# A change to a kernel

A Trainium2 kernel in raw Bass. Each change is traced through the code before it is run; then its result is given, and at the end why.

## The inputs

From the reference program:

~~~python
D_MODEL = 1024
BATCH = 1
SEQ = 1024
DEPTH = 1
DEC_BATCH = 8
DEC_SEQ = 4
PAST_LEN = 1024
PAGE_SIZE = 128
HEAD_DIM = 64
NSA_HEADS = 8
NSA_GROUPS = 2
NSA_HPG = NSA_HEADS // NSA_GROUPS
RET_HEADS = 4
RET_DK = 64
RET_DV = 64
MEM_HEADS = 4
N_MEM = 256
CMP_BLK = 32
CMP_STRIDE = 16
CMP_HID = 256
SLC_BLK = 64
N_SEL = 16
WINDOW = 512
Q_BLK = 128
RET_CHUNK = 128
N_EXPERTS = 32
TOP_K = 4
D_FF = 1024
SWIGLU_LIMIT = 7.0
SWIGLU_ALPHA = 1.702
MOE_BLK = 128
EPS = 1e-6
NEG = -1e30
BIG = 1e9
ROPE_BASE = 10000.0
SLC_RATIO = SLC_BLK // CMP_STRIDE
CMP_OVL = CMP_BLK // CMP_STRIDE - 1
NSA_Q_COLS = NSA_HEADS * HEAD_DIM
NSA_KV_COLS = 2 * NSA_GROUPS * HEAD_DIM
NSA_GATE_COLS = 3 * NSA_HEADS
RET_QK_COLS = RET_HEADS * RET_DK
RET_V_COLS = RET_HEADS * RET_DV
MEM_Q_COLS = MEM_HEADS * HEAD_DIM
SPLIT_SIZES = (NSA_Q_COLS, NSA_KV_COLS, NSA_KV_COLS, NSA_KV_COLS, NSA_GATE_COLS,
               RET_QK_COLS, RET_QK_COLS, RET_V_COLS, RET_V_COLS, MEM_Q_COLS)
~~~

The reference program's inputs, by name, type and shape:

~~~text
x_prompt: float32 [1, 1024, 1024]
x_sample: float32 [8, 4, 1024]
mem_prompt: float32 [1, 256, 1024]
cache_cmp_kv: float32 [1, 80, 128, 2, 2, 64]
cache_slc_kv: float32 [1, 80, 128, 2, 2, 64]
cache_win_kv: float32 [1, 8, 512, 2, 2, 64]
state_ret: float32 [1, 8, 4, 64, 64]
cache_mem_kv: float32 [1, 8, 256, 2, 4, 64]
page_table: int32 [8, 8]
norm1_g: float32 [1, 1024]
w_in: float32 [1, 1024, 2584]
q_norm_g: float32 [1, 64]
k_norm_cmp_g: float32 [1, 64]
k_norm_slc_g: float32 [1, 64]
k_norm_win_g: float32 [1, 64]
cmp_pe_k: float32 [1, 32, 64]
cmp_w1_k: float32 [1, 2048, 256]
cmp_w2_k: float32 [1, 256, 64]
cmp_pe_v: float32 [1, 32, 64]
cmp_w1_v: float32 [1, 2048, 256]
cmp_w2_v: float32 [1, 256, 64]
ret_norm_g: float32 [1, 64]
mem_norm_g: float32 [1, 1024]
w_mem_kv: float32 [1, 1024, 512]
mem_q_norm_g: float32 [1, 64]
mem_k_norm_g: float32 [1, 64]
w_out: float32 [1, 1024, 1024]
norm2_g: float32 [1, 1024]
w_router: float32 [1, 1024, 32]
b_router: float32 [1, 32]
w_up: float32 [1, 32, 1024, 2048]
b_up: float32 [1, 32, 2048]
w_down: float32 [1, 32, 1024, 1024]
b_down: float32 [1, 32, 1024]
~~~

## The kernel

This version passes the check below. Parts that the changes do not touch are left out, as marked.

~~~python
import concourse.bass as bass
from concourse import mybir
from contextlib import ExitStack
ALU = mybir.AluOpType
ACT = mybir.ActivationFunctionType
AX = mybir.AxisListType
F32 = mybir.dt.float32
BF16 = mybir.dt.bfloat16
I32 = mybir.dt.int32
P = 128
D = 1024
KC = D // P
S = 1024
PT = S // P
DB, QS = 8, 4
# ... lines 16 to 19 left out
G, HPG = 2, 4
# ... lines 21 to 28 left out
PAGES, PAGE = 8, 128
# ... lines 30 to 32 left out
NE, TOPK, FF = 32, 4, 1024
# ... lines 34 to 39 left out
NOB = max(min((T * TOPK - n) // OB, n * OB_MAX) for n in range(1, NE + 1))
# ... lines 41 to 79 left out
    for pair in range(2):
# ... lines 81 to 153 left out
def load_prompt(k, eng, r, semaphore):
    prompt = k.o["cmp_p"].rearrange("l b (t m r) k g d -> (l b m) t r (k g) d", m=P, r=2)
    rows_of = k.hid.rearrange("p (t a x) -> p t a x", t=4, a=4)
    for jt in range(4):
        eng.dma_start(rows_of[:, jt].rearrange("p a (r d) -> p r a d", r=2)[:, r], prompt[:, jt, r]).then_inc(semaphore[0], 16)
def phase_project(nc, k):
# ... lines 160 to 166 left out
    with ExitStack() as ctx:
        sb = lambda n, s, d=F32: ctx.enter_context(nc.sbuf_tensor(n, s, d))
        ps = lambda n, s, d=F32: ctx.enter_context(nc.psum_tensor(n, s, d))
# ... lines 170 to 217 left out
        def _(sp):
# ... lines 219 to 291 left out
        def _(pool):
# ... lines 293 to 312 left out
        def _(pe):
# ... lines 314 to 436 left out
        def _(act):
# ... lines 438 to 445 left out
            def evict_z(t):
# ... lines 447 to 451 left out
                for n, (c0, cn) in enumerate(slices(t)):
# ... lines 453 to 462 left out
                    nc.scalar.copy(zz[:R, c0:c0 + cn], zp[s % 2][:R, :cn]).then_inc(s_zev, 1)
# ... lines 464 to 470 left out
            def evict_sample():
# ... lines 472 to 478 left out
                for n in range(4):
                    nc.scalar.copy(zz[:SR, 512 * n:512 * n + 512], zp[0][32 * n:32 * n + 32, :]).then_inc(s_zev, 1)
# ... lines 481 to 503 left out
            def evict_post(t, step):
# ... lines 505 to 507 left out
                if step == 2:
                    act.wait_ge(s_pt, g + 1)
                    if t >= NT:
                        nc.scalar.copy(k.mkT[:, :, (t - NT) * P:(t - NT + 1) * P], pt[g % 2][:, 0:2, :]).then_inc(s_ptev, 1)
# ... lines 512 to 518 left out
                if step == 3 and t < NT:
                    act.wait_ge(s_pt, g + 3)
                    nc.scalar.copy(k.rT[:, 0:4, :R], pt[g % 2][:, :, :R]).then_inc(s_ptev, 1)
                    act.wait_ge(s_pt, g + 4)
                    nc.scalar.copy(k.rT[:, 4:6, :R], pt[(g + 1) % 2][:, 0:2, :R]).then_inc(s_ptev, 1)
# ... lines 524 to 537 left out
        def _(dve):
# ... lines 539 to 601 left out
            def retention(t):
# ... lines 603 to 606 left out
                for pair in range(2):
                    for a in range(2):
                        own = slice(64 * a, 64 * a + 64)
                        state = Rbd[pair][own, own]
                        ins = nc.vector.scalar_tensor_tensor(out=state, in0=state, scalar=C[own, at["decay"]][:, pair:pair + 1],
                                                             in1=oR[own, 256 + 64 * pair:320 + 64 * pair], op0=ALU.mult, op1=ALU.add)
# ... lines 613 to 635 left out
def phase_compress(nc, k):
    i, o, at, C, B = k.i, k.o, k.at, k.C, k.B
    SEQ = [("T", 0, 0), ("T", 0, 1), ("M", 0, 0), ("M", 0, 1), ("T", 1, 0), ("S", 0, 0), ("T", 1, 1), ("N", 0, 0),
           ("S", 0, 1), ("M", 1, 0), ("T", 2, 0), ("S", 1, 0), ("M", 1, 1), ("T", 2, 1), ("N", 1, 0), ("S", 1, 1),
           ("M", 2, 0), ("S", 2, 0), ("M", 2, 1), ("N", 2, 0), ("S", 2, 1)]
    with ExitStack() as ctx:
        sb = lambda n, s, d=F32: ctx.enter_context(nc.sbuf_tensor(n, s, d))
        ps = lambda n, s, d=F32: ctx.enter_context(nc.psum_tensor(n, s, d))
        sem = k.sem
        xT = [sb(f"x2T{j}", [P, 4, G, 512]) for j in range(2)]
# ... lines 646 to 671 left out
        s_t, s_te = sem("pairs_transposed"), [sem("pairs_evicted_dve"), sem("pairs_evicted_act")]
# ... lines 673 to 686 left out
        for op, gi, kv in SEQ:
            if op == "T":
                first_t[gi, kv] = nt_
                nt_ += SRC[gi][1] * G
            if op == "M":
# ... lines 692 to 695 left out
        nT = lambda gi: SRC[gi][1] * G
# ... lines 697 to 699 left out
        def _(sp):
# ... lines 701 to 709 left out
            for j, n in enumerate(("k", "v")):
# ... lines 711 to 718 left out
        def _(pool):
# ... lines 720 to 724 left out
        def _(act):
# ... lines 726 to 728 left out
            for op, gi, kv in SEQ:
                nb = SRC[gi][1]
                if op == "T":
                    for m in range(nT(gi)):
                        n = first_t[gi, kv] + m
                        if n % 2 == 1:
# ... lines 735 to 741 left out
                            nc.scalar.copy(by_phase(xT[kv][:, m // G, m % G, :]), in_order(tp[n % 3])).then_inc(s_te[1], 1)
# ... lines 743 to 749 left out
                if op == "M":
# ... lines 751 to 773 left out
        def _(pe):
            ident = C[:, at["ident"]]
            def retention():
# ... lines 777 to 779 left out
                for e in range(2):
                    pe.wait_ge(s_te[e], done_by(3, e))
# ... lines 782 to 798 left out
            for op, gi, kv in SEQ:
                b0, nb = SRC[gi]
                if op == "T":
# ... lines 802 to 808 left out
                    for m in range(nT(gi)):
                        n = first_t[gi, kv] + m
                        if n >= 3:
                            for e in range(2):
                                pe.wait_ge(s_te[e], done_by(n - 2, e))
                        for jt in range(4):
                            if gi != 1:
                                mm = nc.tensor.transpose(tp[n % 3][:, jt, :], x2_of[gi][m // G][:, jt, kv * G + m % G, :], ident)
                                continue
                            for r in range(2):
                                c0 = 256 * r + 64 * (kv * G + m % G)
                                mm = nc.tensor.matmul(tp[n % 3][64 * r:64 * r + 64, jt, :], k.x2_rows[m // G][:, jt, c0:c0 + 64], ident,
                                                      start=True, stop=True)
                        mm.then_inc(s_t, 1)
                if op == "M":
# ... lines 824 to 834 left out
                    for e in range(2):
                        pe.wait_ge(s_te[e], done_by(n_t, e))
                    for hh in range(2):
# ... lines 838 to 845 left out
                        if gi == 0 and hh == 0:
                            pe.wait_ge(s_bp, kv + 1)
                            for part in range(2):
                                mm = nc.tensor.matmul(bp[:, HID * kv + part:HID * kv + part + 1], sq_r[:, part * P:part * P + P], share[:],
# ... lines 850 to 853 left out
                if op == "S":
# ... lines 855 to 857 left out
                    h4 = lambda hh: hid[:, kv, hh, :nb * 126].rearrange("p (b g n) -> p g b n", g=G, n=NCMP)
                    if kv == 0:
# ... lines 860 to 862 left out
                        for g in range(G):
# ... lines 864 to 867 left out
                    else:
                        if gi >= 1:
                            pe.wait_ge(s_vc, gi)
                        for b in range(nb):
                            for g in range(G):
                                for hh in range(2):
                                    mm = nc.tensor.matmul(vcp[:NCMP, (b * G + g) * HD:(b * G + g + 1) * HD],
# ... lines 875 to 883 left out
        def _(dve):
# ... lines 885 to 906 left out
            def turned(gi, kv):
                for m in range(nT(gi)):
                    n = first_t[gi, kv] + m
                    if n % 2 == 0:
# ... lines 911 to 915 left out
                        nc.vector.tensor_copy(by_phase(xT[kv][:, m // G, m % G, :]), in_order(tp[n % 3])).then_inc(s_te[0], 1)
# ... lines 917 to 949 left out
            for op, gi, kv in SEQ:
# ... lines 951 to 954 left out
                if (op, gi, kv) == ("M", 2, 0):
                    normalise()
                if op == "T":
                    turned(gi, kv)
                if op == "M" and gi == 0:
# ... lines 960 to 981 left out
def phase_prompt(nc, k):
    i, o, at, C, B = k.i, k.o, k.at, k.C, k.B
    wide = lambda x: UNITS[x][1] >= 4 and UNITS[x][0] in ("L", "W")
    win = lambda qt: list(range(max(0, qt - 4), qt + 1))
    UNITS = []
    for qt in range(PT):
        UNITS.append(("C", qt, 0))
        for c in range(HPG):
            for kind in ("L", "W"):
                UNITS.append((kind, qt, c))
# ... lines 992 to 997 stand in the diff
            if not 0 <= y < len(UNITS) or x - y != (1 if UNITS[y][1] >= 4 else 2):
                continue
            kind, qt, c = UNITS[y]
            if kind in ("C", "M"):
                parts = [[0], [1]]
            else:
                tiles = list(enumerate(range(qt + 1) if kind == "L" else win(qt)))
                parts = [tiles[n:n + 2] for n in range(0, len(tiles), 2)]
            pending += [(y, part) for part in parts]
        room = DUE[UNITS[x][0]] if x < len(UNITS) and UNITS[x][1] >= 4 else len(pending)
        AT.append(list(range(len(STEPS), len(STEPS) + min(room, len(pending)))))
# ... lines 1009 to 1016 stand in the diff
        ex_by.append(n)
    banks = lambda x: (0, 1) if wide(x) else (x % 2,)
    with ExitStack() as ctx:
        sb = lambda n, s, d=F32: ctx.enter_context(nc.sbuf_tensor(n, s, d))
        ps = lambda n, s, d=F32: ctx.enter_context(nc.psum_tensor(n, s, d))
        sem = k.sem
        identb, causb, winb = sb("ident_b", [P, P], BF16), sb("causal_b", [P, P], BF16), sb("winlow_b", [P, P], BF16)
        cmpb = sb("cmpmask_b", [P, PT, NCMP], BF16)
        kcz = sb("kc_by_group", [P, 2 * NCMP])
        Pb = [sb(f"P{j}", [P, G, 1664]) for j in range(2)]
        spare = [t[:].rearrange("p t x -> p (t x)") for t in (k.rg, k.oret, k.rT)]
# ... lines 1028 to 1033 stand in the diff
        ptp = [ps(f"PTp{j}", [P, 512]) for j in range(2)]
        op = [ps(f"attn_out{j}", [P, 512]) for j in range(2)]
        s_m, s_sg = sem("masks_ready"), sem("gates_ready")
        s_sc, s_nm, s_ex, s_p = sem("scores_done"), sem("neg_max_ready"), sem("exp_done"), sem("p_scaled")
        s_t, s_te = sem("p_transposed"), sem("pT_evicted")
        s_rt, s_re = sem("ret_transposed"), sem("ret_evicted")
        s_pv, s_o = sem("value_step_done"), sem("attn_out_copied")
        s_dc, s_out, s_z = sem("prompt_dve_chain"), sem("ret_state_stored"), sem("zero_ready")
        s_qz = sem("queries_zeroed")
        pbuf = lambda qt, c: Pb[(HPG * qt + c) % 2]
        base = lambda kind: 0 if kind == "L" else 1024
        width = lambda kind, qt: P * (qt + 1 if kind == "L" else len(win(qt)))
        block = ctx.enter_context(nc.Block())
        @block.sync
        def _(sp):
            for h in range(4):
                own = slice(64 * (h % 2), 64 * (h % 2) + 64)
                sp.dma_start(o["ret_p"][0, 0, h], k.Rbd[h // 2][own, own]).then_inc(s_out, 16)
            sp.dma_start(k.slot_dram.rearrange("e (r s) w -> (e r) (s w)", r=4), i["empty_slots"].rearrange("e (r s) w -> (e r) (s w)", r=4)).then_inc(s_out, 16)
            sp.wait_ge(s_z, 1)
# ... lines 1054 to 1062 stand in the diff
            sp.wait_ge(s_sc, ex_by[-1])
            load_memory(sp, k, (4, 5))
        @block.gpsimd
        def _(pool):
# ... lines 1067 to 1072 stand in the diff
            ident = C[:, at["ident"]]
            def scores(x):
                kind, qt, c = UNITS[x]
                q = slice(qt * P, qt * P + P)
                t = sc[x % 2]
                before = [y for y in range(max(0, x - 2), x) if set(banks(y)) & set(banks(x))]
                for y in before:
                    pe.wait_ge(s_nm if UNITS[y][0] == "C" else s_ex, ex_by[y])
                mask = lambda out, m, stop=True: nc.tensor.matmul(out, identb[:], m, start=False, stop=stop)
                if kind == "C":
                    for cc in range(HPG):
                        nc.tensor.matmul(t[:, cc * 2 * NCMP:(cc + 1) * 2 * NCMP], k.qT[:, cc, q], kcz[:], start=cc == 0, stop=False)
                    mm = mask(t[:, 0:8 * NCMP], cmpb[:, qt, :].unsqueeze(1).broadcast_to([P, 8, NCMP]))
                elif kind == "M":
# ... lines 1087 to 1091 left out
                else:
                    kT, first = (k.ksT, 0) if kind == "L" else (k.kwT, win(qt)[0])
                    n = width(kind, qt)
                    def part(gg, c0, c1, stop=False):
# ... lines 1096 to 1099 left out
                    if not wide(x):
                        for gg in range(G):
                            part(gg, 0, n)
                        for gg in range(G):
                            mm = mask(t[:, 512 * gg + n - P:512 * gg + n], causb[:])
                    else:
                        low = kind == "W"
                        for gg in range(G):
                            part(gg, 0, 512, stop=not low)
                        for gg in range(G):
                            part(gg, 512, n)
                        for gg in range(G):
# ... lines 1112 to 1117 left out
            def turn(y):
                x, part = STEPS[y]
                kind, qt, c = UNITS[x]
                pe.wait_ge(s_p, x + 1)
                if y >= 2:
                    pe.wait_ge(s_te, y - 1)
                out = ptp[y % 2]
                if kind == "C":
                    for cc in range(HPG):
                        mm = nc.tensor.transpose(out[:NCMP, cc * P:cc * P + P], Pc[:, 2 * cc + part[0], :], ident)
                elif kind == "M":
                    for h in range(4):
                        mm = nc.tensor.transpose(out[:, h * P:h * P + P], Pm[:, h, part[0] * P:part[0] * P + P], ident)
                else:
                    p = pbuf(qt, c)
                    for n, (j, kt) in enumerate(part):
                        for g in range(G):
# ... lines 1135 to 1145 stand in the diff
                    if g == 0 and qt == 0:
                        pe.wait_ge(s_re, NT)
                    if g == 0 and qt:
                        pe.wait_ge(s_o, 2 * qt - 1)
                    mm = nc.tensor.matmul(ob[64 * g:64 * g + 64, :], k.vc[:, DB, 64 * g:64 * g + 64], src[:NCMP, :], start=True, stop=False)
                elif kind == "M":
                    if part[0] == 0 and qt:
                        pe.wait_ge(s_o, 2 * qt)
                    for h in range(4):
# ... lines 1155 to 1166 stand in the diff
                if t >= 2:
                    pe.wait_ge(s_re, t - 1)
                for m in range(2):
                    mm = nc.tensor.transpose(op[t % 2][:, m * P:m * P + rows(t)], k.oret[:rows(t), t, m * P:m * P + P],
                                             ident[:rows(t), :rows(t)])
                mm.then_inc(s_rt, 1)
            pe.wait_ge(s_m, 1)
# ... lines 1174 to 1187 stand in the diff
                kind, qt, c = UNITS[x]
                t, r = sc[x % 2], x % 4
                act.wait_ge(s_nm, ex_by[x] - wide(x))
                if kind == "C":
# ... lines 1192 to 1195 left out
                if kind == "M":
                    if qt:
                        act.wait_ge(s_t, last_step[("M", qt - 1, 0)] + 1)
# ... lines 1199 to 1204 left out
                job = HPG * qt + c - 2
                if job >= 0:
                    act.wait_ge(s_t, last_step[(kind, job // HPG, job % HPG)] + 1)
                w, b = width(kind, qt), base(kind)
                for g in range(G):
# ... lines 1210 to 1215 left out
                        ins.then_inc(s_ex, 1)
            def evict(y):
                x, part = STEPS[y]
                kind = UNITS[x][0]
# ... lines 1220 to 1228 stand in the diff
                nc.scalar.copy(k.mixT[:, 4:6, t * P:t * P + rows(t)], src).then_inc(s_re, 1)
            nc.scalar.activation(k.gate[:, 0:PT, :], k.gate[:, 0:PT, :], ACT.Sigmoid).then_inc(s_sg, 1)
            nc.scalar.activation(k.gate[:SR, PT, :], k.gate[:SR, PT, :], ACT.Sigmoid).then_inc(s_sg, 1)
            for x in range(len(AT)):
                for y in AT[x][:1]:
                    evict(y)
                if x < len(UNITS):
                    exponentials(x)
                for y in AT[x][1:]:
                    evict(y)
        @block.vector
        def _(dve):
# ... lines 1241 to 1245 left out
            def maxima(x):
                kind, qt, c = UNITS[x]
# ... lines 1248 to 1252 left out
                if kind == "C":
                    s3 = t[:, 0:8 * NCMP].rearrange("p (h n) -> p h n", h=8)
                    link(red(cst[:, 0, :], s3))
                    if qt:
                        dve.wait_ge(s_t, last_step[("C", qt - 1, 0)] + 1)
                    ins = nc.vector.tensor_tensor(Pc[:], s3, bc(cst[:, 0, :], NCMP), ALU.add)
                elif kind == "M":
                    ins = red(nm[:, r, :].rearrange("p (i a) -> p a i", a=2), t[:].rearrange("p (a i n) -> p a i n", a=2, i=2))
                elif not wide(x):
                    ins = red(nm[:, r, 0:2], t[:].rearrange("p (g n) -> p g n", g=G)[:, :, 0:width(kind, qt)])
# ... lines 1263 to 1267 left out
            def scale(x):
                kind, qt, c = UNITS[x]
                r = x % 4
                dve.wait_ge(s_ex, ex_by[x])
                if kind == "C":
                    link(nc.vector.tensor_reduce(cst[:, 1, :], Pc[:], AX.X, ALU.add))
                    link(nc.vector.reciprocal(cst[:, 1, :], cst[:, 1, :]))
                    branch = k.gate[:, qt, :].rearrange("p (g c x) -> p c g x", g=G, x=3)[:, :, :, 0]
                    link(nc.vector.tensor_tensor(cst[:, 2, :].rearrange("p (c g) -> p c g", g=G),
                                                 cst[:, 1, :].rearrange("p (c g) -> p c g", g=G), branch, ALU.mult))
# ... lines 1278 to 1280 left out
                elif kind == "M":
                    link(nc.vector.reciprocal(rs[:, r, :], den[:, r, :]))
                    ins = nc.vector.tensor_tensor(Pm[:], Pm[:], bc(rs[:, r, :], 256), ALU.mult)
                else:
                    link(nc.vector.reciprocal(rs[:, r, 0:G], den[:, r, 0:G]))
                    w, b = width(kind, qt), base(kind)
                    for g in range(G):
                        p = pbuf(qt, c)[:, g, b:b + w]
                        gt = (g * HPG + c) * 3 + (1 if kind == "L" else 2)
                        ins = nc.vector.tensor_scalar(p, p, rs[:, r, g:g + 1], k.gate[:, qt, gt:gt + 1], ALU.mult, ALU.mult)
                ins.then_inc(s_p, 1)
            def output(n):
# ... lines 1293 to 1299 stand in the diff
                    nc.vector.tensor_copy(k.mixT[:, 0:4, q], op[qt % 2][:].rearrange("p (c x) -> p c x", c=HPG)).then_inc(s_o, 1)
            def spread_queries():
                dve.wait_ge(s_qz, 1)
                for st in range(2):
                    for g in range(G):
# ... lines 1305 to 1308 left out
                for a in range(2):
                    h = slice(64 * a, 64 * a + 64)
                    for m in range(2):
                        for y in range(2):
# ... lines 1313 to 1319 stand in the diff
            link(nc.vector.memset(kcz[:], 0.0))
            for g in range(G):
                nc.vector.tensor_copy(kcz[64 * g:64 * g + 64, g * NCMP:(g + 1) * NCMP], k.kcT[64 * g:64 * g + 64, DB, :])
            nc.vector.tensor_copy(cmpb[:], B[:, at["cmpmask"]].rearrange("p (t n) -> p t n", t=PT)).then_inc(s_m, 1)
            dve.wait_ge(s_sg, 2)
            copied = 0
            for x in range(len(AT)):
                first = x < len(UNITS) and not wide(x) and not (x and wide(x - 1))
                if first:
                    maxima(x)
                if 1 <= x <= len(UNITS):
# ... lines 1331 to 1338 stand in the diff
            while copied < len(ends):
                output(copied)
                copied += 1
def load_caches(eng, k, pool):
    for b in range(DB // 2):
        for pg in range(PAGES):
            if (pg in POOL_PAGES) != pool:
                continue
            n = b * PAGES + pg
            page = eng.value_load(k.pages[0:1, n:n + 1], min_val=0, max_val=k.i["cache_slc_kv"].shape[1] - 1)
            src = k.i["cache_slc_kv"][0, bass.ds(page, 1)].rearrange("o t k g d -> (o t) (k g d)")
            eng.dma_start(k.nat[:, b, pg, :], src).then_inc(k.s_cache_pool if pool else k.s_cache, 16)
        if not pool:
            w = k.i["cache_win_kv"][0, b].rearrange("(m p) k g d -> p m (k g d)", p=P)
            eng.dma_start(k.natw[:, b], w).then_inc(k.s_cache, 16)
# ... lines 1354 to 1357 left out
def load_w_out(eng, k, half, mix_loaded):
    wv = k.i["w_out"][0]
    c0 = slice(half * 512, half * 512 + 512)
    for g in range(G):
# ... lines 1362 to 1364 left out
def phase_sample(nc, k):
# ... lines 1366 to 1371 left out
    with ExitStack() as ctx:
        sb = lambda n, s, d=F32: ctx.enter_context(nc.sbuf_tensor(n, s, d))
        ps = lambda n, s, d=F32: ctx.enter_context(nc.psum_tensor(n, s, d))
        sem = k.sem
        nat, natw = k.nat, k.natw
# ... lines 1377 to 1382 left out
        PTs = k.qT[:, :, 0:512]
# ... lines 1384 to 1389 left out
        ob = ps("sob", [P, 512])
        s_mem, s_w_mix = k.s_mem, sem("w_out_mix_rows_loaded")
        s_t, s_te = sem("cache_transposed"), [sem("cacheT_evicted_dve"), sem("cacheT_evicted_act")]
# ... lines 1393 to 1395 left out
        s_pv, s_og, s_ot, s_mix = sem("s_values_done"), sem("s_values_copied"), sem("s_out_transposed"), sem("s_mix_written")
# ... lines 1397 to 1399 left out
        s_keys_w, s_vals_w = (sem(f"window_{name}_loaded") for name in ("keys", "values"))
        def load_half(eng, c0, pages, loaded):
            for b in range(NB):
                for pg in pages:
# ... lines 1404 to 1406 left out
                    eng.dma_start(nat[:, b, pg, c0:c0 + P], src[:, c0:c0 + P]).then_inc(loaded(b), 16)
        def load_window_half(eng, c0, semaphore):
            for b in range(NB):
                w = i["cache_win_kv"][0, NB + b].rearrange("(m p) k g d -> p m (k g d)", p=P)
                eng.dma_start(natw[:, b, :, c0:c0 + P], w[:, :, c0:c0 + P]).then_inc(semaphore, 16)
        sp_pages = [pg for pg in range(PAGES) if pg not in POOL_PAGES]
        @block.sync
        def _(sp):
# ... lines 1415 to 1420 left out
            sp.wait_ge(s_pv, 1)
            for m in range(2):
                load_half(sp, P, SP_HALF[m], lambda b: k.s_vals)
            sp.wait_ge(s_pv, 2)
# ... lines 1425 to 1428 left out
        def _(pool):
# ... lines 1430 to 1432 left out
            pool.wait_ge(s_pv, 1)
# ... lines 1434 to 1436 left out
        def _(pe):
            ident = C[:, at["ident"]]
            four = range(4)
            def turn(ch):
# ... lines 1441 to 1446 left out
                for u in four:
# ... lines 1448 to 1453 left out
                    if n >= 3:
                        for e in range(2):
                            pe.wait_ge(s_te[e], evicted(n - 2, e))
                    for m in four:
                        if st == 2:
                            src = nat_m[2 * u + j][:, m % 2, (m // 2) * P:(m // 2 + 1) * P]
                        else:
                            src = nat[:, u, 4 * j + m, 0:P] if j < 2 else natw[:, u, m, 0:P]
                        mm = nc.tensor.transpose(tp[n % 3][:, m, :], src, ident)
                    mm.then_inc(s_t, 1)
            def score(ch):
                st, j = CHUNKS[ch]
                for e in range(2):
                    pe.wait_ge(s_te[e], evicted(4 * ch + 4, e))
                if st == 2:
                    for m in range(2):
                        for u in four:
                            mm = nc.tensor.matmul(ob[32 * u:32 * u + 32, 0:256], Qm(2 * u + j, m), kT[:, ch % 2, u, m * 256:m * 256 + 256],
# ... lines 1472 to 1509 left out
            def values(st):
                if st == 0:
                    pe.wait_ge(s_ex, 4)
                else:
                    pe.wait_ge(s_og, 2)
                steps = [(PTs[:, 2, m * P:(m + 1) * P], lambda b, m=m: natw[:, b, m, P:2 * P]) for m in four]
                steps += [(PTs[:SR, 3, P:2 * P], lambda b: k.vw[:SR, PT, :]), (PTs[:NCMP, 3, 2 * P:3 * P], lambda b: k.vc[:, NB * st + b, :])]
                steps += [(PTs[:, pg // 4, (pg % 4) * P:(pg % 4 + 1) * P], lambda b, pg=pg: nat[:, b, pg, P:2 * P]) for pg in range(PAGES)]
                steps += [(PTs[:SR, 3, 0:P], lambda b: k.vs[:SR, PT, :])]
                for n, (pT, v) in enumerate(steps):
                    if n == 0:
                        pe.wait_ge(s_pe[0], 4 * st + 2)
                        if st == 1:
                            pe.wait_ge(s_vals_w, 16 * NB)
                    if n == 6:
                        pe.wait_ge(s_pe[1], st + 1)
                        if st == 1:
                            pe.wait_ge(k.s_vals, 64 * NB)
                            pe.wait_ge(k.s_vals_pool, 64 * NB)
                    if n in (10, 14):
                        pe.wait_ge(s_pe[0], 4 * st + (3 if n == 10 else 4))
                    for b in four:
                        mm = nc.tensor.matmul(ob[32 * b:32 * b + 32, 0:P], pT[:, 32 * b:32 * b + 32], v(b),
                                              start=n == 0, stop=n == len(steps) - 1)
                mm.then_inc(s_pv, 1)
# ... lines 1535 to 1559 left out
            for e in range(2):
                pe.wait_ge(s_te[e], evicted(20, e))
            turn_p(0)
            values(0)
# ... lines 1564 to 1571 left out
            for y in range(2):
                for m in range(2):
                    for x in four:
                        mm = nc.tensor.matmul(ob[32 * x:32 * x + 32, 256 * y:256 * y + 256], PTs[:, 0, m * P + 32 * x:m * P + 32 * x + 32],
                                              nat_m[2 * x + y][:, m, 256:512], start=m == 0, stop=m == 1)
            mm.then_inc(s_pv, 1)
# ... lines 1578 to 1590 left out
            for e in range(2):
                pe.wait_ge(s_te[e], evicted(32, e))
            turn_p(1)
            values(1)
            first_half(range(6, KC))
            turn_out(1)
        def evict_keys(eng, copy, ch, e):
            for u in range(4):
                n = 4 * ch + u
                if turned_by[n] != e:
                    continue
# ... lines 1602 to 1604 left out
                copy(kT[:, ch % 2, u, :], tp[n % 3][:].rearrange("p a b -> p (a b)")).then_inc(s_te[e], 1)
        @block.scalar
        def _(act):
# ... lines 1608 to 1614 left out
            def turned_p(st):
                act.wait_ge(s_pt, 6 * st + 3)
                nc.scalar.copy(PTs[:, 0, :], tp[1][:].rearrange("p a b -> p (a b)")).then_inc(s_pe[1], 1)
            load_memory(act, k, (6, 7))
            exponential(Pr[:, CM:], sN[:, 64:64 + NCMP], nm[:, 0, 0:1], den[:, 0, 0:1], 1)
            for ch in range(5):
                evict_keys(act, nc.scalar.copy, ch, 1)
            window_softmax(0, 3)
            selected_softmax(0, 2)
            exponential(Pm[:], ob[:, 0:256], nm[:, 2, 0:1], den[:, 2, 0:1], 4)
            turned_p(0)
            act.wait_ge(s_pt, 5)
            act.wait_ge(s_pv, 1)
            load_window_half(act, P, s_vals_w)
            exponential(Pr[:, CM:], sN[:, 64:64 + NCMP], nm[:, 1, 0:1], den[:, 1, 0:1], 5)
            act.wait_ge(s_pv, 2)
            load_w_out(act, k, 0, s_w_mix)
            for ch in range(5, 8):
                evict_keys(act, nc.scalar.copy, ch, 1)
# ... lines 1634 to 1637 left out
        def _(dve):
# ... lines 1639 to 1697 left out
            def turned_window(st):
                dve.wait_ge(s_pt, 6 * st + 1)
                nc.vector.tensor_copy(PTs[:, 2, :], tp[2][:].rearrange("p a b -> p (a b)")).then_inc(s_pe[0], 1)
                dve.wait_ge(s_pt, 6 * st + 2)
                nc.vector.tensor_copy(PTs[:SR, 3, P:2 * P], tp[0][:SR, 0, :])
                nc.vector.tensor_copy(PTs[:NCMP, 3, 2 * P:3 * P], tp[0][:NCMP, 1, :]).then_inc(s_pe[0], 1)
            def turned_selected(st):
                dve.wait_ge(s_pt, 6 * st + 4)
                nc.vector.tensor_copy(PTs[:, 1, :], tp[2][:].rearrange("p a b -> p (a b)")).then_inc(s_pe[0], 1)
                dve.wait_ge(s_pt, 6 * st + 5)
                nc.vector.tensor_copy(PTs[:SR, 3, 0:P], tp[0][:SR, 0, :]).then_inc(s_pe[0], 1)
            def mix(st):
                dve.wait_ge(s_ot, 1 if st == 0 else 3)
                for g in range(G):
# ... lines 1712 to 1728 left out
            mx(nm[:, 2, 0:1], ob[:, 0:256]).then_inc(s_nm, 1)
# ... lines 1730 to 1734 left out
            dve.wait_ge(s_pv, 1)
            nc.vector.tensor_copy(og, ob[:, 0:P]).then_inc(s_og, 1)
            dve.wait_ge(s_pt, 6)
            nc.vector.tensor_copy(PTs[:, 0, 0:2 * P], tp[1][:, 0:2, :].rearrange("p a b -> p (a b)")).then_inc(s_pm, 1)
            cmp_softmax(1)
            mix(0)
            dve.wait_ge(s_pv, 2)
            nc.vector.tensor_copy(om, ob[:]).then_inc(s_og, 1)
# ... lines 1743 to 1759 left out
            dve.wait_ge(s_pv, 3)
            nc.vector.tensor_copy(og, ob[:, 0:P]).then_inc(s_og, 1)
            mix(1)
def phase_moe(nc, k):
    i, at, C, B = k.i, k.at, k.C, k.B
    with ExitStack() as ctx:
        sb = lambda n, s, d=F32: ctx.enter_context(nc.sbuf_tensor(n, s, d))
        ps = lambda n, s, d=F32: ctx.enter_context(nc.psum_tensor(n, s, d))
        sem = k.sem
        w = k.w_out
        nat = k.nat[:].rearrange("p b s x -> p (b s x)")
        natw = k.natw[:].rearrange("p b m x -> p (b m x)")
# ... lines 1772 to 1779 left out
        x2 = [natw[:, 2 * D + D * j:2 * D + D * j + D] for j in range(2)]
# ... lines 1781 to 1785 left out
        hot, M = sb("onehot", [P, 2, TOPK, NE]), sb("chosen", [P, NT, NE])
        v8, i8, f8 = sb("top8", [P, 8]), sb("top8_at", [P, 8], mybir.dt.uint32), sb("top4_at", [P, TOPK])
        gd, gs = sb("gate_exp", [P, 2, TOPK]), sb("gate_sum", [P, 2])
        pair = sb("token_gate", [P, PT, TOPK, 2])
        slot, hd = sb("slot", [P, NE]), sb("slot_hot", [P, TOPK, NE])
# ... lines 1791 to 1797 left out
        got, turned = sb("slot_rows", [P, 2, 32, 2]), sb("slot_columns", [P, 2, 2, 32])
# ... lines 1799 to 1813 left out
        ob = h[0][:, 0:NOB * NE].rearrange("p (n e) -> p n e", n=NOB)
# ... lines 1815 to 1824 left out
        s_t, s_te, s_ted, s_r, s_l = (sem("x2_transposed"), sem("e_hT_ready"), sem("e_hT_ready_dve"), sem("e_routed"),
# ... lines 1826 to 1909 left out
        def _(sp):
# ... lines 1911 to 2000 left out
        def _(pool):
# ... lines 2002 to 2012 left out
            for t in range(PT):
                pool.wait_ge(s_d, t + 1)
                for j in range(TOPK):
                    nc.gpsimd.indirect_dma_start(out=slots, out_offset=at_rows(dest[:, t, j:j + 1]),
                                                 in_=pair[:, t, j, :], in_offset=None).then_inc(s_sc, 16)
# ... lines 2018 to 2058 left out
        def _(pe):
# ... lines 2060 to 2081 left out
            def turn(t):
                for y in range(2):
                    pe.wait_ge(s_x2, 2 * t + 1 + y)
                    if t >= 1:
                        pe.wait_ge(s_te, 2 * t - 1 + y)
# ... lines 2087 to 2090 left out
            def turn_sample(y):
                pe.wait_ge(s_x2, 2 * PT + 1 + y)
                pe.wait_ge(s_te, 2 * PT - 1 + y)
                nc.tensor.transpose(tp[y][:, 0, :], x2[0][:, y * P:y * P + P], ident).then_inc(s_t, 1)
            def router(t):
                if t >= 1:
                    pe.wait_ge(s_l, t)
                for y in range(2):
                    pe.wait_ge(s_te, 2 * t + 1 + y)
# ... lines 2100 to 2103 left out
            def router_parts(t):
                for y in range(2):
                    pe.wait_ge(s_te, 2 * t + 1 + y)
# ... lines 2107 to 2115 left out
            def router_sample(y):
                if y == 0:
                    pe.wait_ge(s_te, 2 * PT + 1)
# ... lines 2119 to 2126 left out
            def ranks(t):
# ... lines 2128 to 2132 left out
                nc.tensor.matmul(rk[:R, 0:NE], B[:, at["before"]][:, :R], M[:, t, :], start=False, stop=True).then_inc(s_rk, 1)
# ... lines 2134 to 2238 left out
        def _(act):
# ... lines 2240 to 2249 left out
            def evict(t):
                for y in range(2):
# ... lines 2252 to 2254 left out
                    nc.scalar.copy(hT_e[:, 4 * y:4 * y + 4, :], tp[y][:]).then_inc(s_te, 1)
                if t < PT - 1:
                    act.wait_ge(s_ra, t + 1)
                    nc.scalar.copy(partial, rp[:, P:2 * P]).then_inc(s_rb, 1)
# ... lines 2259 to 2282 left out
            nc.scalar.copy(hT_e[:, 0, :], tp[0][:, 0, :]).then_inc(s_te, 1)
# ... lines 2284 to 2299 left out
            nc.scalar.copy(gate, spread[:, 8 * NE:16 * NE]).then_inc(s_gc, 1)
# ... lines 2301 to 2305 left out
            def body(n, N, e, behind=None):
                need(act, s_yT, n * 8)
                if isinstance(n, int):
                    nc.scalar.copy(gate_n[:, n % 2], gate[:, bass.ds(e * 8, 8)]).then_inc(s_gn, 1)
# ... lines 2310 to 2312 left out
                nc.scalar.copy(bd[:], k.bdT[:, bass.ds(e * 8, 8)]).then_inc(s_bd, 1)
# ... lines 2314 to 2342 left out
        def _(dve):
# ... lines 2344 to 2374 left out
            def choose(t):
                R = rows(t)
                L = k.logits[:R, t % 2, :]
# ... lines 2378 to 2387 left out
                V.tensor_tensor(before_me[:, t + 1, :], before_me[:, t, :], M[:, t, :], ALU.add).then_inc(s_m, 1)
# ... lines 2389 to 2392 left out
            def destinations(t):
# ... lines 2394 to 2397 left out
                if t < PT:
# ... lines 2399 to 2401 left out
                    V.tensor_scalar(pair[:, t, :, 1], gd[:, t % 2, :], gs[:, t % 2:t % 2 + 1], None, ALU.mult).then_inc(s_d, 1)
# ... lines 2403 to 2423 left out
            V.tensor_copy(number[:], C[:NE, at["part"]].broadcast_to([NE, P]))
# ... lines 2425 to 2475 left out
            link(V.scalar_tensor_tensor(out=mine[:, 0:1], in0=op[1][0][:NE, NE:NE + 1], scalar=float(NE), in1=C[:NE, at["part"]],
                                        op0=ALU.mult, op1=ALU.subtract))
# ... lines 2478 to 2615 left out
def program(nc, i, o, at):
    k = Ctx()
    k.i, k.o = i, o
    with ExitStack() as ctx:
        taken = []
        def sem(name):
            taken.append(nc.alloc_semaphore(name))
# ... lines 2623 to 2636 left out
        k.cnt, k.key, k.order = sb("expert_rows", [P, NE]), sb("size_key", [P, NE]), sb("expert_order", [P, NE], I32)
        k.buT, k.bdT = sb("b_up_T", [P, NE * 16]), sb("b_down_T", [P, NE * 8])
        k.early = sb("w_up0", [P, 2, KC, 512])
        with ExitStack() as att:
# ... lines 2641 to 2643 left out
            part = lambda off, a, b: shared[:, off:off + a * b].rearrange("p (a b) -> p a b", a=a)
# ... lines 2645 to 2656 left out
            k.pe_c, k.gkc, k.s_enc = k.key[:].rearrange("p (j c) -> p j c", j=2), k.cnt[:, 0:1], sem("encodings_loaded")
# ... lines 2658 to 2681 left out
            with ExitStack() as dec:
                k.nat = dec.enter_context(nc.sbuf_tensor("cache_rows", [P, DB // 2, PAGES, 256], F32))
                k.natw = dec.enter_context(nc.sbuf_tensor("window_rows", [P, DB // 2, 4, 256], F32))
# ... lines 2685 to 2731 left out
~~~

## The check

Each version is built for the chip and then run in the instruction-level simulator with its race detector on. The run must end, and the outputs must be finite and agree with the reference within bounds. A version can fail by a data race, a semaphore race, a deadlock, NaN or inf, wrong values, a read of memory that it has not written, or a refusal by the build. The simulator fills memory that was never written with NaN and refuses most reads of bytes that still belong to an earlier tile.

## Change 1, to the kernel above

~~~diff
--- before.py
+++ after.py
@@ -992,6 +992,7 @@
             if c == 0:
                 UNITS.append(("M", qt, 0))
     DUE = {"L": 3, "W": 3, "M": 2, "C": 2}
+    PAIRS, MAX_CREDIT = 12, 4
     STEPS, AT, last_step, pending = [], [], {}, []
     for x in range(len(UNITS) + 4):
         for y in (x - 2, x - 1):
@@ -1009,8 +1010,51 @@
         for _ in AT[x]:
             last_step[UNITS[pending[0][0]]] = len(STEPS)
             STEPS.append(pending.pop(0))
-    last_q = [last_step[("W", qt, HPG - 1)] for qt in range(PT)]
     NPT, LAG = 4, 2
+    paired = lambda u: UNITS[u][0] in ("L", "W") and UNITS[u][1] < PT - 1
+    JOBS, even = [], {}
+    for y, (u, part) in enumerate(STEPS):
+        kind, qt, c = UNITS[u]
+        if not paired(u):
+            JOBS.append((y,))
+        elif c % 2 == 0:
+            even[kind, qt, c, part[0][0]] = y
+        else:
+            JOBS.append((even[kind, qt, c - 1, part[0][0]], y))
+    last_pair = max(n for n, job in enumerate(JOBS) if len(job) == 2)
+    job_of = {y: n for n, job in enumerate(JOBS) for y in job}
+    last_m = [max(n for n, job in enumerate(JOBS) if UNITS[STEPS[job[0]][0]][:2] == ("M", qt)) for qt in range(PT)]
+    last_q = [max(n for n, job in enumerate(JOBS) if UNITS[STEPS[job[0]][0]][:2] == ("W", qt)) for qt in range(PT)]
+    slot, earlier_job, held = {}, {}, []
+    SINGLE = [y for y, (u, part) in enumerate(STEPS) if not paired(u)]
+    for r, y in enumerate(SINGLE):
+        slot[y] = r % NPT
+        if r >= NPT:
+            earlier_job[y] = job_of[SINGLE[r - NPT]]
+    for n in range(len(JOBS)):
+        if len(JOBS[n]) == 2:
+            for c, y in enumerate(JOBS[n]):
+                slot[y] = 2 * (len(held) % PAIRS) + c
+            if len(held) >= PAIRS:
+                earlier_job[JOBS[n][0]] = held[len(held) - PAIRS]
+            held.append(n)
+    JOBS_AT, issued_by, n_jobs, credit = [], [], 0, 0
+    for x in range(len(AT)):
+        JOBS_AT.append([])
+        for m in range(0, len(AT[x]), 2):
+            turned = AT[x][m:m + 2]
+            credit, run = min(credit + len(turned), MAX_CREDIT), []
+            forced = max([earlier_job[y] for y in range(turned[-1] + 1, turned[-1] + 3) if y in earlier_job] + [-1])
+            while n_jobs < len(JOBS) and JOBS[n_jobs][-1] <= turned[-1] - LAG and (credit >= len(JOBS[n_jobs]) or n_jobs <= forced):
+                kind, qt, _ = UNITS[STEPS[JOBS[n_jobs][0]][0]]
+                if kind == "M" and qt and n_jobs > forced and last_q[qt - 1] >= (issued_by[x - 2] if x > 1 else 0):
+                    break
+                credit -= len(JOBS[n_jobs])
+                run.append(n_jobs)
+                n_jobs += 1
+            assert n_jobs > forced
+            JOBS_AT[x].append(run)
+        issued_by.append(n_jobs)
     ex_by, n = [], 0
     for x in range(len(UNITS)):
         n += 2 if wide(x) else 1
@@ -1028,6 +1072,9 @@
         zero, Pm = spare[0][:, 0:D], spare[0][:, D:2 * D].rearrange("p (h n) -> p h n", h=4)
         PTs = [spare[1][:, 512 * j:512 * j + 512] for j in range(NPT)]
         Pc = spare[2][:, 0:8 * NCMP].rearrange("p (h n) -> p h n", h=8)
+        rows_of = [t.rearrange("p b m x -> p (b m x)") for t in (k.nat[:], k.natw[:])]
+        pair_home = lambda q: rows_of[q // 8][:, 1024 * (q % 8):1024 * (q % 8) + 1024].rearrange("p (c x) -> p c x", c=2)
+        turned_home = lambda y: pair_home(slot[y] // 2)[:, slot[y] % 2, :] if paired(STEPS[y][0]) else PTs[slot[y]]
         nm, den, rs = sb("neg_max", [P, 4, 4]), sb("den", [P, 4, 4]), sb("p_scale", [P, 4, 4])
         cst = sb("cmp_stats", [P, 3, 8])
         sc = [ps(f"scores{j}", [P, 1024]) for j in range(2)]
@@ -1054,9 +1101,10 @@
             for rows_dram in (k.acc_dram, k.h_dram):
                 sp.dma_start(rows_dram[T:T + PAD, :].rearrange("(b p) d -> p b d", p=PAD // 2),
                              zero[:PAD // 2].unsqueeze(1).broadcast_to([PAD // 2, 2, D])).then_inc(s_out, 16)
-            load_caches(sp, k, False)
             sp.dma_start(o["win_s"].rearrange("l b s k g d -> (l b) s (k g d)")[:, :WIN - QS, :],
                          i["cache_win_kv"].rearrange("l b s k g d -> (l b) s (k g d)")[:, QS:, :]).then_inc(s_out, 16)
+            sp.wait_ge(s_pv, last_pair + 1)
+            load_caches(sp, k, False)
             sp.wait_ge(s_out, 16 * 7 + 16)
             sp.wait_ge(s_t, last_step[("M", PT - 1, 0)] + 1)
             load_memory(sp, k, (0, 1))
@@ -1067,6 +1115,7 @@
             nc.gpsimd.memset(zero[:], 0.0).then_inc(s_z, 1)
             nc.gpsimd.memset(k.Qf, 0.0)
             nc.gpsimd.memset(k.Qm_all, 0.0).then_inc(s_qz, 1)
+            pool.wait_ge(s_pv, last_pair + 1)
             load_caches(pool, k, True)
         @block.tensor
         def _(pe):
@@ -1135,11 +1184,12 @@
                             c0 = base(kind) + j * P
                             mm = nc.tensor.transpose(out[:, (2 * n + g) * P:(2 * n + g + 1) * P], p[:, g, c0:c0 + P], ident)
                 mm.then_inc(s_t, 1)
-            def values(y):
+            def values(n):
+                y = JOBS[n][-1]
                 x, part = STEPS[y]
                 kind, qt, c = UNITS[x]
                 pe.wait_ge(s_te, y + 1)
-                src = PTs[y % NPT]
+                src = turned_home(y)
                 ob = op[(qt + (kind == "M")) % 2]
                 if kind == "C":
                     g = part[0]
@@ -1155,12 +1205,20 @@
                         b = 64 * (h % 2)
                         mm = nc.tensor.matmul(ob[b:b + 64, (h // 2) * P:(h // 2 + 1) * P], k.mv[:, part[0], h * 64:h * 64 + 64],
                                               src[:, h * P:h * P + P], start=part[0] == 0 and h < 2, stop=part[0] == 1 and h >= 2)
+                elif not paired(x):
+                    v = k.vs if kind == "L" else k.vw
+                    for m, (j, kt) in enumerate(part):
+                        for g in range(G):
+                            mm = nc.tensor.matmul(ob[64 * g:64 * g + 64, c * P:c * P + P], v[:, kt, 64 * g:64 * g + 64],
+                                                  src[:, (2 * m + g) * P:(2 * m + g + 1) * P], start=False,
+                                                  stop=kind == "W" and kt == qt and c == HPG - 1)
                 else:
                     v = k.vs if kind == "L" else k.vw
-                    for n, (j, kt) in enumerate(part):
+                    pair = pair_home(slot[y] // 2)
+                    for m, (j, kt) in enumerate(part):
                         for g in range(G):
-                            mm = nc.tensor.matmul(ob[64 * g:64 * g + 64, c * P:c * P + P], v[:, kt, 64 * g:64 * g + 64],
-                                                  src[:, (2 * n + g) * P:(2 * n + g + 1) * P], start=False,
+                            mm = nc.tensor.matmul(ob[64 * g:64 * g + 64, (c - 1) * P:(c + 1) * P], v[:, kt, 64 * g:64 * g + 64],
+                                                  pair[:, :, (2 * m + g) * P:(2 * m + g + 1) * P], start=False,
                                                   stop=kind == "W" and kt == qt and c == HPG - 1)
                 mm.then_inc(s_pv, 1)
             for t in range(NT):
@@ -1174,14 +1232,13 @@
             for x in range(len(AT)):
                 if x < len(UNITS):
                     scores(x)
-                for n in range(0, len(AT[x]), 2):
-                    for y in AT[x][n:n + 2]:
+                for m, run in enumerate(JOBS_AT[x]):
+                    for y in AT[x][2 * m:2 * m + 2]:
                         turn(y)
-                    for y in AT[x][n:n + 2]:
-                        if y >= LAG:
-                            values(y - LAG)
-            for y in range(len(STEPS) - LAG, len(STEPS)):
-                values(y)
+                    for n in run:
+                        values(n)
+            for n in range(n_jobs, len(JOBS)):
+                values(n)
         @block.scalar
         def _(act):
             def exponentials(x):
@@ -1220,9 +1277,9 @@
                 w = NCMP if kind == "C" else P
                 n = 512 if kind in ("C", "M") else 2 * P * len(part)
                 act.wait_ge(s_t, y + 1)
-                if y >= NPT:
-                    act.wait_ge(s_pv, y - NPT + 1)
-                nc.scalar.copy(PTs[y % NPT][:w, 0:n], ptp[y % 2][:w, 0:n]).then_inc(s_te, 1)
+                if y in earlier_job:
+                    act.wait_ge(s_pv, earlier_job[y] + 1)
+                nc.scalar.copy(turned_home(y)[:w, 0:n], ptp[y % 2][:w, 0:n]).then_inc(s_te, 1)
             for t in range(NT):
                 act.wait_ge(s_rt, t + 1)
                 src = op[t % 2][:, 0:2 * P].rearrange("p (m x) -> p m x", m=2)[:, :, :rows(t)]
@@ -1293,7 +1350,7 @@
                 qt = n // 2
                 q = slice(qt * P, qt * P + P)
                 if n % 2 == 0:
-                    dve.wait_ge(s_pv, last_step[("M", qt, 0)] + 1)
+                    dve.wait_ge(s_pv, last_m[qt] + 1)
                     nc.vector.tensor_copy(k.mixT[:, 6:8, q], op[(qt + 1) % 2][:, 0:256].rearrange("p (i x) -> p i x", i=2)).then_inc(s_o, 1)
                 else:
                     dve.wait_ge(s_pv, last_q[qt] + 1)
@@ -1313,7 +1370,7 @@
                             dst = k.Qm_all[h].rearrange("p (x y m r) -> p x y m r", x=4, y=2, m=2)[:, :, y, m, 16 * y + (2 * m + a) * QS:16 * y + (2 * m + a + 1) * QS]
                             src = k.mqT[h, m, S:T].rearrange("p (x y q) -> p x y q", y=2, q=QS)[:, :, y]
                             nc.vector.tensor_copy(dst, src)
-            ends = [e for qt in range(PT) for e in (last_step[("M", qt, 0)], last_q[qt])]
+            ends = [e for qt in range(PT) for e in (last_m[qt], last_q[qt])]
             nc.vector.tensor_copy(identb[:], C[:, at["ident"]])
             nc.vector.tensor_copy(causb[:], B[:, at["causal"]])
             nc.vector.tensor_copy(winb[:], B[:, at["winlow"]])
@@ -1331,8 +1388,7 @@
                     scale(x - 1)
                 if x < len(UNITS) and not first:
                     maxima(x)
-                issued = AT[x - 1][-1] if x >= 1 and AT[x - 1] else -1
-                while copied < len(ends) and ends[copied] + LAG <= issued:
+                while x >= 1 and copied < len(ends) and ends[copied] < issued_by[x - 1]:
                     output(copied)
                     copied += 1
             spread_queries()
~~~

### Trace

1. Hunks in order.
 - Constants: `PAIRS, MAX_CREDIT = 12, 4`.
 - Schedule: `last_q` by step is replaced by `JOBS`, `even`, `job_of`, `last_m`, `last_q`, `slot`, `earlier_job`, `JOBS_AT`, `issued_by`. Counts on `s_pv` become job numbers.
 - Homes: `rows_of`, `pair_home`, `turned_home` place paired transposes in `k.nat`/`k.natw`.
 - sync and gpsimd: `load_caches` moves behind `wait_ge(s_pv, last_pair + 1)`.
 - PE: `values(n)` takes a job; a paired branch writes 256 columns of `op`. The loop issues `JOBS_AT`.
 - ACT: `evict` waits on `earlier_job` and writes `turned_home(y)`.
 - DVE: `output` and `ends` use `last_m`/`last_q`; the copying condition uses `issued_by[x - 1]`.

2. Job building. The units of each qt are C, L0, W0, M, L1, W1, L2, W2, L3, W3. For qt=0 the steps are C 0,1; L0 2; W0 3; M 4,5; L1 6; W1 7; L2 8; W2 9; L3 10; W3 11. `JOBS` begins (0),(1),(4),(5),(2,6),(3,7),(8,10),(9,11), so `last_m[0]`=3 and `last_q[0]`=7. Last members rise through the list, and the key `(kind, qt, c - 1, part[0][0])` always exists because the even head's step is earlier with the same tiles. Pairs per qt 0..6 are 4, 4, 8, 8, 12, 12, 14 (62 in all). qt=7 is single throughout.

3. Homes. `k.nat` holds 4·8·256 = 8192 floats per partition, which is 8 homes of 1024. `k.natw` holds 4·4·256 = 4096, which is 4 homes. q in 0..7 maps to nat and q in 8..11 to natw at 0..3, exactly 12. No access leaves a tensor and no SBUF is added.

4. Operand legality. `pair[:, :, (2m+g)P:...]` is [128, 2, 128] from SBUF, into `ob[64g:64g+64, (c-1)P:(c+1)P]`, 256 fp32 columns inside one bank. The flat output against a 3-D moving operand has the same element count and order, as in `mask` with its [P, 8, NCMP] operand. Home c=0 lands in head c-1's columns and c=1 in head c's, which is the right split. v depends only on g and kt, so both heads share the stationary operand.
 Is every byte read written first? `evict` writes `n = 2 * P * len(part)` columns on 128 rows for both members, and both parts have equal length. `pe.wait_ge(s_te, y + 1)` uses the last member; ACT evicts in y order and the count covers the even member too. This closes.

5. Accumulation. C writes all 512 columns of each 64-row half with `start=True`; the single and paired branches use `start=False`. Jobs of one qt keep C ahead of its pairs. The Trainium skill's PSUM page says a matmul without the first flag adds where the bit is set, so reordering only changes the order of sums. M uses the other `op` bank, so its clear does not touch this group.

6. Slot reuse. For pair p ≥ 12 only the even member gets `earlier_job`. Could the odd member overwrite a live half? ACT evicts the even member first, and it already waited for `held[p-12]`, whose matmuls read both halves. Closed. Singles wait on the single four back; their slots are `r % NPT`.

7. Cache loads against the homes. PE increments `s_pv` once per job in list order, and the skill's TensorE page says matmuls complete in program order. At `last_pair + 1` every pair job has finished reading, and every ACT write to a home was awaited through `s_te` before those reads. Both sync and gpsimd have the wait before `load_caches`. Before the change these loads ran into the same tensors early in this phase, so no prompt data was living there. Nothing in the printed prompt code waits for the loads, so the delay makes no cycle. The win_s transfer stays before the wait, so 16·7+16 still counts 4+1+2+1 = 8 transfers. The destinations of `load_memory` are left out; its calls keep their places and waits.

8. Does the assertion hold? `forced` covers the next two steps, and a break is taken only when `n_jobs > forced`; so the only obstacle is `JOBS[forced][-1] <= turned[-1] - LAG`. In qt=7, with turned[-1]=y, step y+2 forces single y-2: equality, allowed. For pairs the tightest is qt=6 with 14 pairs: p=61 (W2 part 2) needs 49 (L0/L1 part 1), a whole L2 and more back. qt=5 p=36 needs 24 and p=47 needs 35, the last of qt=4. M(qt+1) needs M(qt). All hold.

9. Eviction against PE. `turn(y)` waits for evict y-2, which may wait for an earlier job. The jobs needed by a group were forced in the preceding group, so they stand earlier in the PE stream. The values of a run need steps ≤ turned[-1]-2, already turned, with evictions whose jobs are issued. ACT's `evict(AT[x][0])` before `exponentials(x)` needs only jobs from earlier groups. Closed.

10. PE against DVE copies. DVE copies a result finished in PE trip x0 at trip x0+1, after `maxima(x0+1)`, which needs `scores(x0+1)`. So a consumer within trip x0 would deadlock; from x0+1 on it is safe.
 Unforced M: the break demands `last_q[qt - 1] < issued_by[x - 2]`, hence DVE copies at trip x-1 at the latest. Safe.
 Forced M skips the break: can it meet `last_q` in the same trip? For small qt, M(qt) is forced by M(qt+1) approaching (M3 two steps earlier, by p=28); C(qt+1) approaching already forced C(qt) and so `last_q[qt-1]`. From L3/W3 of qt to L0/W0 of qt+1 there are at least two trips.

11. Later forced M. L0 of qt=5 (p=36) forces pair 24, hence M4. But p=35 (W2 part 2 of qt=4) already forced pair 23 = `last_q[3]`; eight or more steps lie between the two forcing groups, and `DUE` allows at most three per trip. For qt=6, p=47 forced `last_q[4]`, and M5 follows at p=48, again past L3 and W3. For M6, p=59 forced `last_q[5]`, still farther back. In qt=7, C7's first step is forced near its second following step, bringing out `last_q[6]`; M7 is nine steps after C7's first, so at least two trips later. The large drain at x=80 comes after M7 is turned. Closed.

12. C(qt) waits for `2 * qt - 1`, the copy of M(qt-1), without a break. Could both fall in one trip? All pairs of qt-1 lie between: four at least, cost 8. A qt below 4 trip has one group with credit at most 4; later trips before the drain at x=80 have at most two groups against 8 or more pairs. When forced, M(qt-1) was already forced at M(qt), units before C(qt+1), for qt up to 5; for C6 and C7 too it is forced in an earlier trip. Closed.

13. Tail. Jobs left after the loop run in order; DVE's final `while copied < len(ends)` copies the rest. `last_m[qt] + 1` and `last_q[qt] + 1` are job counts matching `s_pv`, and only PE increments it.

14. The riskiest new access is the cache DMA into `k.nat`/`k.natw` over live paired transposes; `wait_ge(s_pv, last_pair + 1)` on both issuing engines closes it. The next risk, a forced M in the trip of its predecessor's last job, is kept apart by pair spacing. No fault was found; the forecast is a pass, with a remainder for the left-out lines and the hand-counted schedule.

Verdict before the run: it passes the check (chance of passing: 88 in 100).

### Result

The version passed the check. It also gave the right result on a Trainium2 chip.

## Why change 1 passed

A near version deadlocked:

~~~text
DeadlockException: Deadlock detected!
simulate(): machine quiescent with 25 timeline(s) still parked — deadlock:
  core 0 I-4099: parked on SemWait { wait: SyncWait { sync_type: semaphore, id: 127, ant_name: Some("value_step_done"), wait_mode: sem_ge_imm, wait_value: Some(90), wait_reg: None }, receive_overhead_ns: 0 }
  core 0 I-4396: parked on SemWait { wait: SyncWait { sync_type: semaphore, id: 127, ant_name: Some("value_step_done"), wait_mode: sem_ge_imm, wait_value: Some(90), wait_reg: None }, receive_overhead_ns: 8 }
[cut]
~~~

From that version to this one:

~~~diff
--- before.py
+++ after.py
@@ -1026,37 +1026,34 @@
     last_m = [max(n for n, job in enumerate(JOBS) if UNITS[STEPS[job[0]][0]][:2] == ("M", qt)) for qt in range(PT)]
     last_q = [max(n for n, job in enumerate(JOBS) if UNITS[STEPS[job[0]][0]][:2] == ("W", qt)) for qt in range(PT)]
+    slot, earlier_job, held = {}, {}, []
+    SINGLE = [y for y, (u, part) in enumerate(STEPS) if not paired(u)]
+    for r, y in enumerate(SINGLE):
+        slot[y] = r % NPT
+        if r >= NPT:
+            earlier_job[y] = job_of[SINGLE[r - NPT]]
+    for n in range(len(JOBS)):
+        if len(JOBS[n]) == 2:
+            for c, y in enumerate(JOBS[n]):
+                slot[y] = 2 * (len(held) % PAIRS) + c
+            if len(held) >= PAIRS:
+                earlier_job[JOBS[n][0]] = held[len(held) - PAIRS]
+            held.append(n)
     JOBS_AT, issued_by, n_jobs, credit = [], [], 0, 0
     for x in range(len(AT)):
         JOBS_AT.append([])
-        for n in range(0, len(AT[x]), 2):
-            turned = AT[x][n:n + 2]
+        for m in range(0, len(AT[x]), 2):
+            turned = AT[x][m:m + 2]
             credit, run = min(credit + len(turned), MAX_CREDIT), []
-            while n_jobs < len(JOBS) and JOBS[n_jobs][-1] <= turned[-1] - LAG and credit >= len(JOBS[n_jobs]):
+            forced = max([earlier_job[y] for y in range(turned[-1] + 1, turned[-1] + 3) if y in earlier_job] + [-1])
+            while n_jobs < len(JOBS) and JOBS[n_jobs][-1] <= turned[-1] - LAG and (credit >= len(JOBS[n_jobs]) or n_jobs <= forced):
                 kind, qt, _ = UNITS[STEPS[JOBS[n_jobs][0]][0]]
-                if kind == "M" and qt and (last_q[qt - 1] >= n_jobs - len(run) or last_q[qt - 1] >= (issued_by[x - 2] if x > 1 else 0)):
+                if kind == "M" and qt and n_jobs > forced and last_q[qt - 1] >= (issued_by[x - 2] if x > 1 else 0):
                     break
                 credit -= len(JOBS[n_jobs])
                 run.append(n_jobs)
                 n_jobs += 1
+            assert n_jobs > forced
             JOBS_AT[x].append(run)
         issued_by.append(n_jobs)
-    SINGLE = [y for y, (u, part) in enumerate(STEPS) if not paired(u)]
-    slot, earlier_job = {}, {}
-    for r, y in enumerate(SINGLE):
-        slot[y] = r % NPT
-        if r >= NPT:
-            earlier_job[y] = job_of[SINGLE[r - NPT]]
-    owner, held = [-1] * PAIRS, {}
-    for y, (u, part) in enumerate(STEPS):
-        kind, qt, c = UNITS[u]
-        if not paired(u):
-            continue
-        n = job_of[y]
-        if n not in held:
-            held[n] = min(range(PAIRS), key=lambda q: owner[q])
-            if owner[held[n]] >= 0:
-                earlier_job[y] = owner[held[n]]
-            owner[held[n]] = n
-        slot[y] = 2 * held[n] + c % 2
     ex_by, n = [], 0
     for x in range(len(UNITS)):
~~~

The easiest place to break is the PE–ACT ring over the transpose homes. `turn(y)` waits for the eviction of step y-2. That eviction may wait at `act.wait_ge(s_pv, earlier_job[y] + 1)`, and PE is the only engine that increments `s_pv`. If PE has not placed that job earlier in its own stream, both engines stop. This rule comes from the code.

The credit alone does not ensure it. Even-c steps complete no pair job, so `min(credit + len(turned), MAX_CREDIT)` discards credit, and the odd units then add jobs costing 2 each. `forced` covers the two steps after each group, overrides both the credit and the M break, and `assert n_jobs > forced` checks it at build time.

The near version has neither `forced` nor the assertion, and its M break could also hold back later pairs. Its homes were handed out oldest first, the same rotation, so the issue rule is the difference that matters. Query tiles 0 to 6 give 62 pairs plus 28 singles, so `last_pair + 1` is 90. The two printed waits on 90 are likely the cache loads on sync and gpsimd, waiting behind the ring. The cut message does not show the ring itself, nor whether lost credit or the M break started it.

The trace in hindsight. The forecast was right; steps 8 and 9 decided it, since they show each needed job placed before the turn that depends on it.

Step 11 is false: "For M6, p=59 forced `last_q[5]`, still farther back". Pair 60 needs pair 48, the first of query tile 6, and M6 stands before it in `JOBS`. So M6 is forced by the step right after the one that forces pair 47. Counting `AT` puts the first forcing at the latest in the last group of trip 68 and the second in the first group of trip 69. That trip boundary keeps them apart, and the trace did not count it. Step 14's "kept apart by pair spacing" fails there too: the spacing is one step.

The run settles that doubt for this schedule. The `load_memory` destinations in step 7 rested on left-out lines.

To carry over. When a static schedule delays consumers while a ring of buffers is reused, check that each consumer freeing a slot is placed in its engine's stream before the first instruction that depends on the refill. Check also that a forced issue that skips a guard meant for another engine's copy still falls in a later trip than the job whose result that engine copies.
